# A change to a kernel

A Trainium2 kernel in raw Bass. Each change is traced through the code before it is run; then its result is given, and at the end why.

## The inputs

From the reference program:

~~~python
D_MODEL = 1024
BATCH = 1
SEQ = 256
DEPTH = 2
N_MEM = 256
EPS = 1e-6
NEG_INF = -1e30
MOBA_HEADS = 8
MOBA_HEAD_DIM = 64
MOBA_WIDTH = MOBA_HEADS * MOBA_HEAD_DIM
MOBA_BLOCK = 256
MOBA_TOPK = 3
MOBA_Q_CHUNK = 32
ROPE_THETA = 10000.0
SSM_WIDTH = 512
SSM_GROUP = 16
SSM_GROUPS = SSM_WIDTH // SSM_GROUP
SSM_STATE = 64
DT_MIN = 1e-3
DT_MAX = 1e-1
GDN_HEADS = 4
GDN_HEAD_DIM = 128
GDN_WIDTH = GDN_HEADS * GDN_HEAD_DIM
GDN_CONV = 4
GDN_CHUNK = 64
XA_HEADS = 4
XA_HEAD_DIM = 128
XA_WIDTH = XA_HEADS * XA_HEAD_DIM
D_FF = 2816
N_EXPERTS = 8
TOP_K = 2
N_DENSE = (DEPTH + 1) // 2
N_MOE = DEPTH // 2
N_BRANCH = 3
IN_SIZES = (MOBA_WIDTH, MOBA_WIDTH, MOBA_WIDTH,
            SSM_WIDTH,
            GDN_WIDTH, GDN_WIDTH, GDN_WIDTH,
            GDN_HEADS, GDN_HEADS,
            GDN_WIDTH,
            D_MODEL, D_MODEL, D_MODEL)
D_IN = 3 * MOBA_WIDTH + SSM_WIDTH + 4 * GDN_WIDTH + 2 * GDN_HEADS + N_BRANCH * D_MODEL
~~~

The reference program's inputs, by name, type and shape:

~~~text
x: float32 [1, 256, 1024]
mem: float32 [1, 256, 1024]
positions: int32 [1, 256]
norm_mix: float32 [2, 1024]
w_in: float32 [2, 1024, 7176]
ssm_a_re: float32 [2, 32, 64]
ssm_a_im: float32 [2, 32, 64]
ssm_log_dt: float32 [2, 32]
ssm_b_re: float32 [2, 32, 64, 16]
ssm_b_im: float32 [2, 32, 64, 16]
ssm_c_re: float32 [2, 32, 16, 64]
ssm_c_im: float32 [2, 32, 16, 64]
ssm_d: float32 [2, 512]
ssm_w_glu: float32 [2, 512, 2048]
gdn_conv: float32 [2, 4, 1536]
gdn_a_log: float32 [2, 4]
gdn_dt_bias: float32 [2, 4]
gdn_norm: float32 [2, 128]
w_up_moba: float32 [2, 512, 1024]
w_up_gdn: float32 [2, 512, 1024]
w_out: float32 [2, 1024, 1024]
norm_xa: float32 [2, 1024]
norm_mem: float32 [2, 1024]
xa_wq: float32 [2, 1024, 512]
xa_wk: float32 [2, 1024, 512]
xa_wv: float32 [2, 1024, 512]
xa_wo: float32 [2, 512, 1024]
norm_ffn: float32 [2, 1024]
ffn_w_gate: float32 [1, 1024, 2816]
ffn_w_up: float32 [1, 1024, 2816]
ffn_w_down: float32 [1, 2816, 1024]
moe_w_router: float32 [1, 1024, 8]
moe_w_gate: float32 [1, 8, 1024, 2816]
moe_w_up: float32 [1, 8, 1024, 2816]
moe_w_down: float32 [1, 8, 2816, 1024]
norm_final: float32 [1024]
~~~

## The kernel

This version passes the check below. Parts that the changes do not touch are left out, as marked.

~~~python
import math
from contextlib import ExitStack
import concourse.bass as bass
from concourse import mybir
def hybrid_trunk(nc: bass.Bass, x_d, mem_d, positions_d, norm_mix_d, w_in_d, a_re_d, a_im_d, log_dt_d,
                 b_re_d, b_im_d, c_re_d, c_im_d, ssm_d_d, w_glu_d, conv_d, a_log_d, dt_bias_d,
                 gdn_norm_d, w_up_moba_d, w_up_gdn_d, w_out_d, norm_xa_d, norm_mem_d, wq_d, wk_d, wv_d,
                 wo_d, norm_ffn_d, ffn_gate_d, ffn_up_d, ffn_down_d, router_d, moe_gate_d, moe_up_d,
                 moe_down_d, norm_final_d, out_d):
    F32 = mybir.dt.float32
    I32 = mybir.dt.int32
    ALU = mybir.AluOpType
    ACT = mybir.ActivationFunctionType
    AX = mybir.AxisListType
    P = 128
    SEQ, D = x_d.shape[1], x_d.shape[2]
    DEPTH = w_in_d.shape[0]
    NT = SEQ // P
    KD = D // P
    W = w_up_moba_d.shape[1]
    KW = W // P
    EPS = 1e-6
    NEG = -1e30
    MH, MD = 8, 64
    GH, GD, GL = 4, 128, 64
    NCHUNK = SEQ // GL
    XH, XD = 4, 128
# ... lines 28 to 40 left out
    NSLOT = 3
# ... lines 42 to 48 left out
    NLATE = 3
# ... lines 50 to 68 left out
    U_U, U_Q, U_CONV, U_LATE = 0, 1, 11 - NLATE, 14 - NLATE
    U_GLU, U_UPM, U_WK, U_WV, U_UPG, U_OUT, U_WQ, U_WO = 14, 16, 17, 18, 19, 20, 22, 23
    NUNIT = 24
    GRP, NGRP = 1024, 6
# ... lines 73 to 92 left out
    with ctx:
# ... lines 94 to 97 left out
        def over(name, shape, at):
            return nc.alloc_sbuf_tensor_at(name, shape, mybir.dt.float32r, offset=at)
        def sem(name):
            return ctx.enter_context(nc.semaphore(name))
# ... lines 102 to 117 left out
        hT_at = next_at()
        hT = sb("hT", [P, KD, SEQ])
        memT = sb("memT", [P, KD, SEQ])
        qk_at = next_at()
# ... lines 122 to 131 left out
        phase_at = next_at()
# ... lines 133 to 135 left out
        h_tok = gates[:, :, :].rearrange("p t n -> p (t n)")[:, 2 * D:4 * D].rearrange("p (t n) -> p t n", t=NT)
# ... lines 137 to 150 left out
        before = sb("before", [P, P])
# ... lines 152 to 173 left out
        ss, rstd = st[:, 0:2], st[:, 2:4]
# ... lines 175 to 231 left out
        xnT = rx.take(KD, SEQ)
        memnT = hT[:, :, :]
        mem_tok = merged
        xkT = gates[:, 0, 0:D].rearrange("p (h n) -> p h n", h=XH)
        x_v = gates[:, 0, D:2 * D].rearrange("p (m n) -> p m n", m=NT)
        xqT = rx.take(XH, SEQ)
        xp = [rx.take(NT, SEQ) for _ in range(XH)]
# ... lines 239 to 245 stand in the diff
        f_act = [rf.take(FC) for _ in range(NT)]
        rf.take(2 * KD * P + 2 * FC // P * SEQ)
        r_log = rf.take(NT, NE)
# ... lines 249 to 270 left out
        MIX = 4
# ... lines 272 to 275 left out
        split = [split_mix[:, i] for i in range(MIX)] + [split_end[:, i] for i in range(NGRP - MIX)]
        op_at = NT * 3 * FC
        assert op_at + 2 * KD * SEQ + 2 * FC // P * SEQ <= end_at and rf.at <= end_at
        fx = over("fx", [P, 2, KD, SEQ], phase_at + 4 * op_at)
# ... lines 280 to 287 left out
        HI, LO = 0, 1
# ... lines 289 to 300 left out
        phase_r = over("phase_r", [P, 8 * GRP], phase_at)
        h_lo = merged_r[HI]
        def h_hi(k):
            return m_r[HI][:, k, :] if k < KD // 2 else half_r(3)[:, (k - KD // 2) * SEQ:(k - KD // 2 + 1) * SEQ]
        UNIT_HI = ([half_r(i) for i in (0, 1, 2, 4)]
                   + [phase_r[:, i * GRP:(i + 1) * GRP] for i in (0, 1, 2, 4)]
                   + [phase_r[:, i * GRP:(i + 1) * GRP] for i in (3, 5, 6, 7)]
                   + [half_r(i) for i in (0, 1, 2, 4)]
                   + [half_r(3), half_r(5), merged_flat[:, 0:GRP], merged_flat[:, GRP:2 * GRP]]
                   + [half_r(i) for i in (0, 1, 2, 4)]
# ... lines 311 to 318 stand in the diff
            at = (j % NSLOT) * SLOT + i * GRP
            return ring_r[:, at:at + GRP]
        def conv_tmp(c, t):
            return gates[:, t, 3 * 512 + c * 512:3 * 512 + (c + 1) * 512]
        gain_bc = gates[:, :, :].rearrange("p t n -> p (t n)")[:, 5 * D:6 * D]
        B = [ctx.enter_context(nc.psum_tensor(f"bank{i}", [P, 512], F32)) for i in range(8)]
# ... lines 325 to 327 left out
        slot_full = [sem(f"slot_full{s}") for s in range(NSLOT)]
        piece_full = [slot_full[0], slot_full[1], sem("piece_full2"), slot_full[2]]
        split_hi, split_lo, split_used = sem("split_hi"), sem("split_lo"), sem("split_used")
# ... lines 331 to 336 left out
        norm_sq, norm_ss, norm_h, norm_ps, hT_ready = sem("norm_sq"), sem("norm_ss"), sem("norm_h"), sem("norm_ps"), sem("hT_ready")
# ... lines 338 to 363 left out
        diag_ready, row_rstd_ps = sem("diag_ready"), sem("row_rstd_ps")
        og_ss, og_rs, og_ready, og_ps = sem("og_ss"), sem("og_rs"), sem("og_ready"), sem("og_ps")
# ... lines 366 to 373 stand in the diff
        matrix_ready, he_ps, sm_ps, sm_ready, ye_ready, sc_ps, sc_used = (
            sem(n) for n in ("matrix_ready", "he_ps", "sm_ps", "sm_ready", "ye_ready", "sc_ps",
                             "sc_used"))
        gu_th, gu_a, act_ready, act_tr, actT_ready, y_added = (
            sem(n) for n in ("gu_th", "gu_a", "act_ready", "act_tr", "actT_ready", "y_added"))
        fin_ready = sem("fin_ready")
        NNORM = 3 * DEPTH + 1
        def multiplied(l, j):
            if j == U_U:
                return ws_ready, 2 * l + 2
            if j < U_GLU:
                return fill_ready, NFILL * l + 2 * (j - U_Q) + 2
            return {U_UPM: (up_ps, 8 * l + 4), U_GLU: (glu_ps, 4 * l + 2), U_GLU + 1: (glu_ps, 4 * l + 4),
                    U_UPG: (up_ps, 8 * l + 8), U_OUT: (wo_ps, 4 * l + 2), U_OUT + 1: (wo_ps, 4 * l + 4),
                    U_WK: (xk_ps, 6 * l + 2), U_WV: (xk_ps, 6 * l + 4), U_WQ: (xk_ps, 6 * l + 6),
                    U_WO: (xo_ps, 4 * l + 4)}[j]
        def slot(j):
# ... lines 391 to 397 stand in the diff
        F_LATE = 2 * (U_LATE - U_Q)
        F_CONV = 2 * (U_CONV - U_Q)
        NEVAC = NFILL - 4
        def unit_splits(l):
# ... lines 402 to 408 stand in the diff
            return 6 * NCH - 2 + i if isinstance(c, int) and c == NCH - 1 else c * 6 + (8 + i)
        def gu_buf(c, i):
            return i + 2 if isinstance(c, int) and c == 0 else i
        def down_buf(c, i):
            return i if isinstance(c, int) and c == NCH - 1 else 4 + i
        def raw_group(s, i):
            return ring[:, s * SLOT + i * GRP:s * SLOT + (i + 1) * GRP]
        def full_at(l, c, s, e=0):
            return slot_after_chunk(l, e, 0, s) + (c - s) * (48 // NSLOT)
# ... lines 418 to 487 left out
        def _(sp):
            x_v_ = x_d[0].rearrange("(t p) n -> p t n", p=P)
            sp.dma_start(x[:, :, :], x_v_).then_inc(x_in, 16)
            def load(pieces, l, j):
                for src, at, width in pieces:
                    n = src.shape[2]
                    dst = slot(j)[:, 0:4096].rearrange("p (k w) -> p k w", w=width)[:, :, at:at + n]
                    sp.dma_start(dst, src).then_inc(slot_full[j % NSLOT], 16)
            def layer_units(l):
                for j, pieces in enumerate(mixer_units(l)):
                    if j >= NSLOT:
                        sp.wait_ge(*multiplied(l, j - NSLOT))
                    elif l > 0:
                        sp.wait_ge(split_lo, 6 * NCH * (experts_before(l) - 1) + UNIT_SPLITS * l + down_at((9, 10, 8)[j], 1) + 1)
# ... lines 502 to 504 left out
            def dense_chunks(l):
# ... lines 506 to 510 left out
                def gate_up(c, s):
                    gu = ring[:, s * SLOT:s * SLOT + 4096].rearrange("p (k b f) -> p k b f", b=2, f=FC)
                    sp.dma_start(gu[:, :, 0, :], gate[c]).then_inc(slot_full[s], 16)
                    sp.dma_start(gu[:, :, 1, :], up[c]).then_inc(slot_full[s], 16)
                def down_(c, s):
                    sp.dma_start(ring[:, s * SLOT + 4096:(s + 1) * SLOT].rearrange("p (k n) -> p k n", n=D),
                                 down[c]).then_inc(slot_full[s], 16)
                def step(c, s):
# ... lines 519 to 523 left out
                    elif not i or c + 1 < NCH:
                        sp.wait_ge(split_lo, gu_at(c + 1 - NSLOT, 3) + (first + 1))
                    if not i or c + 1 < NCH:
                        gate_up(c + 1, (s + 1) % NSLOT)
                    if not i or c >= NSLOT:
                        sp.wait_ge(split_lo, down_at(c - NSLOT, 1) + (first + 1))
# ... lines 530 to 541 left out
            def expert_pieces(l):
# ... lines 543 to 547 left out
                def place_for(kind, n, c):
                    i = piece_at[kind, n, c]
                    if i >= NPIECE:
                        sp.wait_ge(split_lo, first + piece_end[i - NPIECE])
                    else:
                        sp.wait_ge(*multiplied(l, (U_OUT + 1, U_WQ, U_WQ, U_WO)[i]))
# ... lines 554 to 588 left out
        def _(pool):
# ... lines 590 to 703 left out
            for i in range(2):
                for t in range(NT):
                    pool.indirect_dma_start(h_rows_d, bass.IndirectOffsetOnAxis(row_at[:, i, t:t + 1], 0),
                                            h_tok[:, t, :], None).then_inc(rows_in, 16)
# ... lines 708 to 724 left out
        def _(act):
# ... lines 726 to 740 left out
            def squares(src, t, scratch, sums):
                nc.scalar.activation(scratch[:, :, :].rearrange("p k n -> p (k n)")[:, t * D:(t + 1) * D],
                                     src[:, t, :], ACT.Square, accum_out=sums[:, t:t + 1]).then_inc(norm_sq, 1)
            def sum_squares(src, n, scratch=None, sums=ss, out=rstd, tiles=range(NT)):
                for t in tiles:
                    squares(src, t, h_tok if scratch is None else scratch, sums)
                act.wait_ge(norm_sq, NT * (n + 1))
                link(nc.scalar.activation(sums, sums, ACT.Ln, scale=1.0 / D, bias=eps_col[:, 0:1]))
                nc.scalar.activation(out, sums, ACT.Exp, scale=-0.5).then_inc(norm_ss, 1)
# ... lines 750 to 763 left out
            def split_group(at, buf, s, i):
                if not (isinstance(at, int) and at < NGRP):
                    act.wait_ge(split_used, at - (NGRP - 1))
                nc.scalar.activation(split[buf][:, HI, :], raw_group(s, i), ACT.Copy).then_inc(split_hi, 1)
            def unit_split_hi(l, j, groups):
                for i in groups:
                    m = FIRST_SPLIT[j] + i
                    if i == 0:
                        act.wait_ge(slot_full[j % NSLOT], slot_after_unit(l, j))
                    if j == U_LATE + 3:
                        act.wait_ge(split_used, unit_splits(l) + FIRST_SPLIT[U_LATE + 1] + i + 1)
                    if j == U_GLU:
                        act.wait_ge(split_used, unit_splits(l) + i + 1)
                    if j == U_GLU + 1:
                        act.wait_ge(fill_ready, NFILL * (l + 1))
                    if j == U_UPM:
# ... lines 780 to 786 stand in the diff
                s = k % NPIECE
                if i == 0:
                    act.wait_ge(piece_full[s], piece_base(l, s) + piece_sum[k])
                if j >= NBUF:
                    act.wait_ge(split_used, splits_before(l) + j - NBUF + 1)
                nc.scalar.activation(split_e[j % NBUF][:, HI, :], ring[:, s * PIECE + i * HGRP:s * PIECE + (i + 1) * HGRP],
                                     ACT.Copy).then_inc(split_hi, 1)
            act.wait_ge(consts, 1)
            nc.scalar.activation(params[:, 3 * P - 1:3 * P], ident[:, 0:1], ACT.Copy)
            act.wait_ge(par_ps, 1)
            nc.scalar.activation(params[:, 0:P], B[0][:, 0:P], ACT.Copy).then_inc(par_ready, 1)
# ... lines 798 to 801 left out
            nc.scalar.activation(params[:, P:2 * P + 8], B[2][:, 0:P + 8], ACT.Copy).then_inc(par_ready, 1)
# ... lines 803 to 842 left out
            for l in range(DEPTH):
# ... lines 844 to 860 left out
                for f in range(4, F_LATE):
# ... lines 862 to 872 left out
                    else:
                        nc.scalar.activation(conv_tmp(u - U_CONV, t), B[t][:, :], ACT.Copy).then_inc(fill_evac, 1)
                    if i % NQ == 0 and i // NQ + 1 < NQ:
                        table(l, i // NQ + 1)
                    if i == 7:
                        nc.scalar.activation(m_r[HI][:, :, :], hT[:, 0:KD // 2, :], ACT.Copy).then_inc(x_hi, 1)
                        nc.scalar.activation(half_r(3), hT[:, KD // 2:KD, :].rearrange("p k n -> p (k n)"),
                                             ACT.Copy).then_inc(x_hi, 1)
# ... lines 881 to 907 left out
                for i in range(4):
                    act.wait_ge(mtr_ps, 4 * l + i + 1)
                    dst = (mqT, mkT)[i // 2][:, :, (i % 2) * P:(i % 2 + 1) * P]
                    nc.scalar.activation(dst, B[4 + i][:, :].rearrange("p (k n) -> p k n", n=P),
                                         ACT.Copy).then_inc(mtr_ready, 1)
# ... lines 913 to 923 left out
                def moba_pT(h):
# ... lines 925 to 928 left out
                    nc.scalar.activation(mpT[h % 2], B[4 + h % 2][:, 0:3 * P], ACT.Copy).then_inc(ms_pT, 1)
                def moba_oT(j):
                    act.wait_ge(ms_o, MH * l + 2 * j + 2)
                    nc.scalar.activation(m_r[HI][:, j, :], B[6 + j % 2][:, 0:SEQ], ACT.Copy).then_inc(x_hi, 1)
# ... lines 933 to 950 left out
                def keys_copy(b):
                    act.wait_ge(xk_ps, 6 * l + b + 1)
                    nc.scalar.activation(xkT[:, 2 * b:2 * b + 2, :], B[3 if b else 2][:, :].rearrange("p (c n) -> p c n", n=SEQ),
                                         ACT.Copy).then_inc(xk_sb, 1)
                def values_copy(b):
                    act.wait_ge(xk_ps, 6 * l + 2 + b + 1)
                    nc.scalar.activation(x_v[:, b, :], B[2 + b][:, :], ACT.Copy).then_inc(xk_sb, 1)
# ... lines 958 to 968 left out
                act.wait_ge(split_used, unit_splits(l) + FIRST_SPLIT[U_UPM])
# ... lines 970 to 1006 left out
                for t in range(NT):
                    act.wait_ge(kv_ps, 4 * l + t + 1)
                    nc.scalar.activation(k_tok[:, t], B[4 + t][:, :].rearrange("p (h n) -> p h n", h=GH),
                                         ACT.Copy).then_inc(kv_evac, 1)
# ... lines 1011 to 1015 left out
                for k in range(6):
                    for t in range(NT):
                        n = (6 * l + k) * NT + t
                        act.wait_ge(w_ps, n + 1)
                        nc.scalar.activation(W_lvl[:, t], B[t][:, 0:GH * GL].rearrange("p (h n) -> p h n", h=GH),
                                             ACT.Copy).then_inc(w_evac, 1)
# ... lines 1022 to 1036 left out
                for c in range(NCHUNK):
                    rows_ = slice((c % 2) * GL, (c % 2 + 1) * GL)
                    act.wait_ge(o_ps, NCHUNK * l + c + 1)
                    nc.scalar.activation(o_tok[rows_, c // 2], B[5 + c % 2][rows_, :].rearrange("p (h n) -> p h n", h=GH),
                                         ACT.Copy).then_inc(o_evac, 1)
                    if c == 2:
                        norm_factor(0)
                for t in range(NT):
# ... lines 1045 to 1048 left out
                    nc.scalar.activation(g_r[HI][:, :, t * P:(t + 1) * P], B[4 + t][:, :].rearrange("p (k n) -> p k n", n=P),
                                         ACT.Copy).then_inc(x_hi, 1)
# ... lines 1051 to 1053 left out
                for b in range(4):
                    act.wait_ge(mg_ps, 4 * l + b + 1)
                    nc.scalar.activation(merged_r[HI][:, 2 * b:2 * b + 2, :], B[4 + b][:, :].rearrange("p (c n) -> p c n", n=SEQ),
                                         ACT.Copy).then_inc(x_hi, 1)
                unit_split_hi(l, U_OUT + 1, range(4))
                if l % 2 == 1:
                    act.dma_start(gain_bc, norm_ffn_d[l:l + 1, :].to_broadcast([P, D])).then_inc(gain_in, 16)
                n = 2 + 3 * l
# ... lines 1062 to 1067 stand in the diff
                                         ACT.Copy).then_inc(xk_sb, 1)
                def xa_exp(h):
                    act.wait_ge(xs_neg, XH * l + h + 1)
# ... lines 1071 to 1074 left out
                    last.then_inc(xs_exp, 1)
                def xa_pT(h):
                    n_ = XH * l + h
                    act.wait_ge(xs_tr, n_ + 1)
                    if n_ >= 2:
                        act.wait_ge(xs_o, n_ - 1)
                    nc.scalar.activation(xpT[h % 2], B[4 + h % 2][:, :].rearrange("p (c n) -> p c n", n=SEQ),
# ... lines 1082 to 1088 stand in the diff
                    if 1 <= s <= XH:
                        xa_pT(s - 1)
                    if s >= 2:
                        xa_oT(s - 2)
                n = 3 + 3 * l
                if l == DEPTH - 1:
                    act.dma_start(gain_out, norm_final_d.rearrange("(a n) -> a n", a=1).to_broadcast([P, D])).then_inc(gain_in, 16)
# ... lines 1096 to 1102 stand in the diff
                    piece_hi("u", 0, 0, 0)
                if l % 2 == 0:
                    for b in range(4):
                        act.wait_ge(norm_ps, 4 * n + b + 1)
                        for i in range(2):
                            k = 2 * b + i
# ... lines 1109 to 1117 stand in the diff
                    squares(x[:, :, :], 0, h_tok, ss)
                    evac_norm(n, hT[:, :, :], gain_ffn, l * KD, hT_ready, range(2, 4))
                    act.wait_ge(xo_used, 4 * (l + 1))
                    sum_squares(x[:, :, :], n, tiles=range(1, NT))
# ... lines 1122 to 1124 left out
                g0 = splits_before(l)
                if l % 2 == 0:
                    def tail(c):
                        for t in range(NT):
                            act.wait_ge(act_tr, c * NT + (base + t + 1))
                            nc.scalar.activation(f_actT[:, HI, :, t * P:(t + 1) * P],
                                                 B[2 + t][:, 0:2 * P].rearrange("p (k n) -> p k n", n=P),
                                                 ACT.Copy).then_inc(actT_hi, 1)
                    def gate_up_hi(c, s):
                        act.wait_ge(slot_full[s], full_at(l, c, s))
                        for i in range(4):
                            split_group(gu_at(c, i) + g0, gu_buf(c, i), s, i)
# ... lines 1137 to 1144 stand in the diff
                                split_group(down_at(c - 1, i) + g0, down_buf(1, i), (s - 1) % NSLOT, 4 + i)
                        act.wait_ge(split_used, gu_at(c, 3) + (g0 + 1))
                        for t in range(NT):
                            if not (head and l == 0):
# ... lines 1149 to 1151 left out
                    for i in range(2):
                        c = NCH - 1
                        split_group(down_at(c, i) + g0, down_buf(c, i), c % NSLOT, 4 + i)
                    tail(NCH - 1)
                    act.wait_ge(y_added, 4 * (l // 2 + 1))
                else:
                    def take_gathered(n):
                        act.wait_ge(he_ps, n + 1)
                        for b in range(2):
                            nc.scalar.activation(fx_e[n % 2][:, HI, 4 * b:4 * b + 4, :],
                                                 B[6 + b][:, :].rearrange("p (k n) -> p k n", n=P),
                                                 ACT.Copy).then_inc(fx_hi, 1)
                    def take_y(n):
                        act.wait_ge(split_used, g0 + group_at["d", n, NFULL, 0] + 1)
# ... lines 1166 to 1170 left out
                    def tail_hi(n, c):
                        kt = (FW if c < NFULL else FC) // P
                        act.wait_ge(act_tr, base + chunk_at(n, c) + 1)
                        nc.scalar.activation(f_actT_e[:, HI, 0:kt, :],
                                             B[3][:, 0:kt * P].rearrange("p (k n) -> p k n", n=P),
                                             ACT.Copy).then_inc(actT_hi, 1)
                    def gate_tanh_(n, c):
                        w = FW if c < NFULL else FC
                        act.wait_ge(split_used, g0 + group_at["g", n, c, 1] + 1)
# ... lines 1180 to 1182 left out
                    def one_pass(p):
                        n0 = p * NE
                        take_gathered(n0)
                        for e in range(NE):
                            n = n0 + e
                            for c in range(NFULL + 1):
# ... lines 1189 to 1198 left out
                                if c == 3 and scattered(n):
                                    act.wait_ge(sm_ps, scatter_turn(n) + 1)
                                    nc.scalar.activation(scatter_m, B[6][:, 0:2 * P], ACT.Copy).then_inc(sm_ready, 1)
# ... lines 1202 to 1222 left out
        def _(dve):
# ... lines 1224 to 1235 left out
            def split_rest(at, buf, s, i):
                dve.wait_ge(split_hi, at + 1)
                V.tensor_tensor(split[buf][:, LO, :], raw_group(s, i), split[buf][:, HI, :].bitcast(F32),
                                ALU.subtract).then_inc(split_lo, 1)
            def unit_split_lo(l, j, groups):
# ... lines 1241 to 1247 stand in the diff
                V.tensor_tensor(split_e[j % NBUF][:, LO, :], ring[:, s * PIECE + i * HGRP:s * PIECE + (i + 1) * HGRP],
                                split_e[j % NBUF][:, HI, :].bitcast(F32), ALU.subtract).then_inc(split_lo, 1)
            c_ = [s5c[:, i, :] for i in range(14)]
# ... lines 1251 to 1288 left out
            for l in range(DEPTH):
# ... lines 1290 to 1304 left out
                def h_rest(half):
                    dve.wait_ge(x_hi, XS * l + X_H + half + 1)
                    ks = slice(half * (KD // 2), (half + 1) * (KD // 2))
                    hi = m_r[HI][:, :, :].rearrange("p k n -> p (k n)") if half == 0 else half_r(3)
                    V.tensor_tensor(h_lo[:, ks, :].rearrange("p k n -> p (k n)"), hT[:, ks, :].rearrange("p k n -> p (k n)"),
                                    hi.bitcast(F32), ALU.subtract).then_inc(x_lo, 1)
# ... lines 1311 to 1332 left out
                for f in range(4):
                    c, t = f // 2, f % 2
                    dve.wait_ge(fill_ready, NFILL * l + f + 1)
                    src = B[t][:, :].rearrange("p (h c n) -> p h c n", c=2, n=MD // 2)
# ... lines 1337 to 1573 left out
                for k in range(6):
                    for t in range(NT):
# ... lines 1576 to 1580 left out
                        V.tensor_tensor(v, v, B[4 + t][:, :], ALU.subtract).then_inc(xz_ready, 1)
# ... lines 1582 to 1616 left out
                def turned_rest(t):
                    dve.wait_ge(x_hi, XS * l + X_G + t + 1)
                    at = slice(t * P, (t + 1) * P)
                    V.tensor_tensor(g_r[LO][:, :, at], B[4 + t][:, :].rearrange("p (k n) -> p k n", n=P),
                                    g_r[HI][:, :, at].bitcast(F32), ALU.subtract).then_inc(x_lo, 1)
# ... lines 1622 to 1639 left out
                for b in range(4):
                    dve.wait_ge(x_hi, XS * l + X_MG + b + 1)
                    V.tensor_tensor(merged_r[LO][:, 2 * b:2 * b + 2, :], B[4 + b][:, :].rearrange("p (c n) -> p c n", n=SEQ),
                                    merged_r[HI][:, 2 * b:2 * b + 2, :].bitcast(F32), ALU.subtract).then_inc(x_lo, 1)
# ... lines 1644 to 1654 left out
                def xa_max(h):
                    o = slice(NT * h, NT * (h + 1))
                    dve.wait_ge(xs_ps, XH * l + h + 1)
                    link(V.tensor_reduce(x_mx[:, o], B[X_BANK[h]][:, :].rearrange("p (t n) -> p t n", t=NT), AX.X, ALU.max))
                    V.tensor_tensor(x_nm[:, o], x_mx[:, o], x_neg, ALU.mult).then_inc(xs_neg, 1)
                def xa_norm(h):
                    o = NT * h
                    dve.wait_ge(xs_exp, XH * l + h + 1)
                    link(V.reciprocal(x_rs[:, o:o + NT], x_rs[:, o:o + NT]))
# ... lines 1664 to 1675 stand in the diff
                else:
                    piece_lo("g", 0, 0, 0)
                    piece_lo("g", 0, 0, 1)
                def ffn_rest(b):
                    dve.wait_ge(*((fx_hi, 3 * fx_before(l) + b + 1) if b < 3 else (hT_ready, 4 * (4 + 3 * l))))
                    for i in range(2):
                        k = 2 * b + i
                        last = V.scalar_tensor_tensor(fx[:, LO, k, :], B[4 + b][:, i * SEQ:(i + 1) * SEQ],
# ... lines 1684 to 1686 left out
                for i in range(4):
                    n_, t = i // 2, i % 2
                    dve.wait_ge(xo_ps, 4 * l + i + 1)
# ... lines 1690 to 1695 left out
                if l % 2 == 1:
# ... lines 1697 to 1705 left out
                    V.tensor_tensor(r_w[:, :, 0:1], r_max[:, :, 1:2], r_max[:, :, 0:1], ALU.subtract).then_inc(rl_d, 1)
# ... lines 1707 to 1751 left out
                                        ALU.mult).then_inc(rows_used, 1)
                base = acts_before(l)
                if l % 2 == 0:
# ... lines 1755 to 1763 stand in the diff
                            V.tensor_tensor(f_actT[:, LO, :, t * P:(t + 1) * P],
                                            B[2 + t][:, 0:2 * P].rearrange("p (k n) -> p k n", n=P),
                                            f_actT[:, HI, :, t * P:(t + 1) * P].bitcast(F32),
# ... lines 1767 to 1776 stand in the diff
                                    tail(c - 1)
                                if not second:
                                    split_rest(gu_at(c, i) + g0, gu_buf(c, i), s, i)
                            for i in range(2):
                                split_rest(down_at(c - 1, i) + g0, down_buf(1, i), (s - 1) % NSLOT, 4 + i)
                        for t in range(NT):
                            v = c * NT + (base + t + 1)
                            dve.wait_ge(gu_th, v)
                            V.scalar_tensor_tensor(f_a[t], f_th[t], 1.0, B[t][:, 0:FC], ALU.add, ALU.mult).then_inc(gu_a, 1)
                            dve.wait_ge(gu_a, v)
                            if not (head and l == 0):
# ... lines 1788 to 1793 stand in the diff
                        split_rest(down_at(c, i) + g0, down_buf(c, i), c % NSLOT, 4 + i)
                    tail(NCH - 1)
                    dve.wait_ge(split_used, 6 * NCH * (experts_before(l) + 1) + UNIT_SPLITS * (l + 1))
# ... lines 1797 to 1801 left out
                else:
# ... lines 1803 to 1839 left out
                    def tail_lo(n, c):
                        kt = (FW if c < NFULL else FC) // P
                        dve.wait_ge(actT_hi, base + chunk_at(n, c) + 1)
                        V.tensor_tensor(f_actT_e[:, LO, 0:kt, :], B[3][:, 0:kt * P].rearrange("p (k n) -> p k n", n=P),
                                        f_actT_e[:, HI, 0:kt, :].bitcast(F32), ALU.subtract).then_inc(actT_ready, 1)
# ... lines 1845 to 1849 left out
                    def times_up(n, c):
# ... lines 1851 to 1853 left out
                        dve.wait_ge(split_used, g0 + group_at[last_of_up] + 1)
                        dve.wait_ge(gu_a, v + 1)
                        dve.wait_ge(act_tr, v)
                        V.tensor_tensor(mf_act[:, 0:w], mf_a[:, 0:w], B[up_bank(n, c)][:, at:at + w],
                                        ALU.mult).then_inc(act_ready, 1)
                    g0 = splits_before(l)
# ... lines 1860 to 1920 left out
        def _(pe):
# ... lines 1922 to 1951 left out
            def arrived(l, j):
                pe.wait_ge(slot_full[j % NSLOT], slot_after_unit(l, j))
# ... lines 1954 to 1964 left out
            def tokens_out(bank, src, t, w, kt, n0):
                for k in range(kt):
                    last = mm(B[bank][:, :], src[:, k, t * P:(t + 1) * P], w[:, k, n0:n0 + 512],
                              start=k == 0, stop=k == kt - 1)
                return last
            def split_out(l, j, bank, src, t, n0, width, first, last_pass, src_ready=None):
                per_group = GRP // width
                for k in range(4 * per_group):
                    m = FIRST_SPLIT[j] + k // per_group
                    if first and k % per_group == 0:
                        pe.wait_ge(split_lo, unit_splits(l) + m + 1)
# ... lines 1976 to 1982 stand in the diff
                    if last_pass and k % per_group == per_group - 1:
                        freed.then_inc(split_used, 1)
                    last = mm(B[bank][:, :], a[HI], lo, start=False, stop=k == 4 * per_group - 1)
                return last
            for l in range(DEPTH):
# ... lines 1988 to 2035 left out
                def late_gate(f):
                    j, t = U_Q + f // 2, f % 2
                    n_ = j - U_LATE
                    bank = B[2 * (n_ % 2) + t]
# ... lines 2040 to 2043 left out
                    elif t == 0:
                        pe.wait_ge(bu_read, NS5 * (l + 1))
# ... lines 2046 to 2052 stand in the diff
                            pe.wait_ge(split_lo, unit_splits(l) + FIRST_SPLIT[j] + k // 2 + 1)
                        mm(bank[:, :], h_hi(k)[:, at], ws[k][HI], start=k == 0, stop=False)
                        if k < KD - 1:
                            mm(bank[:, :], h_hi(k)[:, at], ws[k][LO], start=False, stop=False)
                    for k in range(KD):
                        if n_ == t == 0 and k % 4 == 0:
                            pe.wait_ge(x_lo, XS * l + X_H + k // 4 + 1)
                        last = mm(bank[:, :], h_lo[:, k, at], ws[k][HI], start=False, stop=False)
                        if t == 1 and k % 2 == 1:
                            last.then_inc(split_used, 1)
                    mm(bank[:, :], h_hi(KD - 1)[:, at], ws[KD - 1][LO], start=False, stop=True).then_inc(fill_ready, 1)
# ... lines 2064 to 2116 left out
                def m_scores(h):
# ... lines 2118 to 2120 left out
                    else:
                        pe.wait_ge(fill_evac, NEVAC * l + F_LATE + 2 * (2 * (NLATE // 2) - 1) - 4 + h + 1)
# ... lines 2123 to 2134 left out
                def m_out(h):
                    n = MH * l + h
                    pe.wait_ge(ms_pT, n + 1)
                    if h >= 4 and h % 2 == 0:
                        pe.wait_ge(x_lo, XS * l + X_M + h // 2 - 1)
# ... lines 2140 to 2296 left out
                for t in range(NT):
# ... lines 2298 to 2303 left out
                    pe.wait_ge(x_lo, XS * l + X_G + t + 1)
# ... lines 2305 to 2314 left out
                for n_ in range(2):
                    for t in range(NT):
                        if n_ == 1:
                            pe.wait_ge(wo_used, 4 * l + t + 1)
                        split_out(l, U_OUT + n_, t, merged_r, t, 0, 512, t == 0, t == 1,
                                  (lambda k: XS * l + X_MG + k // 2 + 1) if n_ == t == 0 else None).then_inc(wo_ps, 1)
# ... lines 2321 to 2329 left out
                def x_scores(h):
# ... lines 2331 to 2333 left out
                    last.then_inc(xs_ps, 1)
                def x_tr(h):
                    n = XH * l + h
                    pe.wait_ge(xs_norm, n + 1)
                    if h >= 2:
                        pe.wait_ge(xs_pT, n - 1)
# ... lines 2340 to 2342 left out
                                      xp[h][:, t, m * P:(m + 1) * P], ident[:, :])
                    last.then_inc(xs_tr, 1)
                def x_out(h):
# ... lines 2346 to 2352 stand in the diff
                    last.then_inc(xs_o, 1)
                for h in range(XH):
                    x_scores(h)
                for s in range(XH + 1):
                    if s < XH:
# ... lines 2358 to 2370 stand in the diff
                pe.wait_ge(xo_used, 4 * (l + 1))
                transpose_quarter(3)
                def split_product(bank, a, w, first, last_one):
# ... lines 2374 to 2383 stand in the diff
                                                 [w[:, a, k, :] for a in (HI, LO)], kk == 0, kk == KD - 1)
                    last.then_inc(split_used, 1)
                def down_group(at, c, i, src, banks, tiles, first, last_one):
                    pe.wait_ge(split_lo, at + 1)
                    w = split[down_buf(c, i)]
                    for t, (t0, t1) in enumerate(tiles):
                        for n_ in range(2):
                            last = split_product(banks[n_][t][:, :], [src[:, a, i, t0:t1] for a in (HI, LO)],
                                                 [w[:, a, n_ * 512:(n_ + 1) * 512] for a in (HI, LO)],
# ... lines 2393 to 2404 left out
                if l % 2 == 0:
                    def at(c, t):
                        return c * NT + (base + t + 1)
                    def first_of_all(c):
                        return isinstance(c, int) and c == 0 and l == 0
                    tiles = [(t * P, (t + 1) * P) for t in range(NT)]
                    g0 = splits_before(l)
                    def flip(c):
                        for t in range(NT):
                            pe.wait_ge(act_ready, at(c, t))
                            if not first_of_all(c):
# ... lines 2416 to 2419 left out
                    def down(c, first, last_one):
                        pe.wait_ge(actT_ready, at(c, NT - 1))
                        for i in range(2):
# ... lines 2423 to 2437 stand in the diff
                    chunk(1)
                    with pe.Fori(0, NCH - 2) as r:
# ... lines 2440 to 2442 left out
                else:
# ... lines 2444 to 2450 left out
                    g0 = splits_before(l)
# ... lines 2452 to 2483 left out
                    def flip(n, c):
                        v = base + chunk_at(n, c)
                        pe.wait_ge(act_ready, v + 1)
# ... lines 2487 to 2490 left out
                    def bank_free(turn):
                        if turn >= 3:
                            n, r = divmod(turn - 3, 2 * NFULL + 1)
                            c, is_up = divmod(r, 2)
                            v = base + chunk_at(n, c) + 1
                            if c == NFULL or is_up:
                                pe.wait_ge(act_ready, v)
                            else:
                                pe.wait_ge(gu_a, v)
                    def input_group(kind, n, c, i, bank):
                        j = group_at[kind, n, c, i]
                        pe.wait_ge(split_lo, g0 + j + 1)
# ... lines 2503 to 2508 left out
                    def output_groups(n, c):
# ... lines 2510 to 2512 left out
                        for i in range(down_groups(c)):
                            j = group_at["d", n, c, i]
                            pe.wait_ge(split_lo, g0 + j + 1)
# ... lines 2516 to 2579 left out
~~~

## The check

Each version is built for the chip and then run in the instruction-level simulator with its race detector on. The run must end, and the outputs must be finite and agree with the reference within bounds. A version can fail by a data race, a semaphore race, a deadlock, NaN or inf, wrong values, a read of memory that it has not written, or a refusal by the build. The simulator fills memory that was never written with NaN and refuses most reads of bytes that still belong to an earlier tile.

## Change 1, to the kernel above

~~~diff
--- before.py
+++ after.py
@@ -239,7 +239,6 @@
         X_BANK = (2, 3, 0, 1)
         x_mx, x_nm, x_rs = (st[:, 16 + i * XH * NT:16 + (i + 1) * XH * NT] for i in range(3))
         xpT = [rx.take(NT, SEQ) for _ in range(2)]
-        x_oT = xnT[:, 0:XH, :]
         rf = Region(phase, PH)
         f_th = [rf.take(FC) for _ in range(NT)]
         f_a = [rf.take(FC) for _ in range(NT)]
@@ -311,8 +310,15 @@
                    + [half_r(i) for i in (3, 1, 2, 4)]
                    + [cv_r[:, i * GRP:(i + 1) * GRP] for i in range(3)] + [half_r(0)]
                    + [half_r(i) for i in (1, 2, 3, 4)])
-        def unit_hi(m):
-            return UNIT_HI[m]
+        x_r = [over("xo_hi", [P, XH, SEQ], phase_at), over("xo_lo", [P, XH, SEQ], qk_at + 4 * (6 * NT * W + 3 * D))]
+        wo_even = over("wo_even", [P, 4 * GRP], qk_at)
+        wo_mem = over("wo_mem", [P, 2 * GRP], hT_at + 4 * KD * SEQ)
+        wo_gate = over("wo_gate", [P, GRP], qk_at + 4 * (6 * NT * W + 4 * D))
+        wo_phase = over("wo_phase", [P, GRP], phase_at + 4 * 6 * GRP)
+        WO_HI = [[wo_even[:, i * GRP:(i + 1) * GRP] for i in range(4)],
+                 [wo_mem[:, 0:GRP], wo_mem[:, GRP:2 * GRP], wo_gate[:, :], wo_phase[:, :]]]
+        def unit_hi(l, m):
+            return UNIT_HI[m] if m < len(UNIT_HI) else WO_HI[l % 2][m - len(UNIT_HI)]
         def unit_raw(j, i):
             return slot(j)[:, i * GRP:(i + 1) * GRP]
         def unit_lo(j, i):
@@ -366,8 +372,8 @@
         x_hi, x_lo = sem("x_hi"), sem("x_lo")
         mg_ready, mg_ps, wo_ps, wo_used = sem("mg_ready"), sem("mg_ps"), sem("wo_ps"), sem("wo_used")
         memn_ready, xk_ps, xk_sb = sem("memn_ready"), sem("xk_ps"), sem("xk_sb")
-        xs_ps, xs_neg, xs_exp, xs_norm, xs_tr, xs_pT, xs_o, xs_oT = (
-            sem(n) for n in ("xs_ps", "xs_neg", "xs_exp", "xs_norm", "xs_tr", "xs_pT", "xs_o", "xs_oT"))
+        xs_ps, xs_neg, xs_exp, xs_norm, xs_tr, xs_pT, xs_o = (
+            sem(n) for n in ("xs_ps", "xs_neg", "xs_exp", "xs_norm", "xs_tr", "xs_pT", "xs_o"))
         xo_ps, xo_used = sem("xo_ps"), sem("xo_used")
         rl_ps, rl_d, rl_e, comb_ready = (sem(n) for n in ("rl_ps", "rl_d", "rl_e", "comb_ready"))
         gain_in, h_gain, place_ready = (sem(n) for n in ("gain_in", "h_gain", "place_ready"))
@@ -391,7 +397,7 @@
             return ring[:, (j % NSLOT) * SLOT:(j % NSLOT) * SLOT + SLOT]
         def experts_before(l):
             return sum(experts(m) for m in range(l))
-        SPLIT_UNITS = [U_LATE + i for i in range(NLATE)] + [U_GLU, U_GLU + 1, U_UPM, U_UPG, U_OUT, U_OUT + 1]
+        SPLIT_UNITS = [U_LATE + i for i in range(NLATE)] + [U_GLU, U_GLU + 1, U_UPM, U_UPG, U_OUT, U_OUT + 1, U_WO]
         FIRST_SPLIT = {j: 4 * i for i, j in enumerate(SPLIT_UNITS)}
         UNIT_SPLITS = 4 * len(SPLIT_UNITS)
         NFILL = 2 * (U_GLU - U_Q)
@@ -402,7 +408,7 @@
             return 6 * NCH * experts_before(l) + UNIT_SPLITS * l
         def splits_before(l):
             return unit_splits(l) + UNIT_SPLITS
-        X_H, X_M, X_G, X_MG, XS = 0, 2, 6, 6 + NT, 10 + NT
+        X_H, X_M, X_G, X_MG, X_XO, XS = 0, 2, 6, 6 + NT, 10 + NT, 10 + NT + XH
         def gu_at(c, i):
             return i if isinstance(c, int) and c == 0 else c * 6 + (i - 2)
         def down_at(c, i):
@@ -780,7 +786,7 @@
                         act.wait_ge(split_used, unit_splits(l) + FIRST_SPLIT[U_GLU] + i + 1)
                     if j == U_OUT + 1:
                         act.wait_ge(split_used, unit_splits(l) + FIRST_SPLIT[U_UPG] + 4)
-                    nc.scalar.activation(unit_hi(m), unit_raw(j, i), ACT.Copy).then_inc(split_hi, 1)
+                    nc.scalar.activation(unit_hi(l, m), unit_raw(j, i), ACT.Copy).then_inc(split_hi, 1)
             def piece_hi(kind, n, c, i):
                 l = DEPTH - 1
                 j, k = group_at[kind, n, c, i], piece_at[kind, n, c]
@@ -1062,6 +1068,7 @@
                 evac_norm(n, xnT, gain_xa, l * KD, hT_ready)
                 act.wait_ge(wo_used, 4 * (l + 1))
                 sum_squares(x[:, :, :], n)
+                unit_split_hi(l, U_WO, range(4))
                 for b in range(2):
                     act.wait_ge(xk_ps, 6 * l + 4 + b + 1)
                     nc.scalar.activation(xqT[:, 2 * b:2 * b + 2, :], B[b][:, :].rearrange("p (c n) -> p c n", n=SEQ),
@@ -1082,7 +1089,7 @@
                                          ACT.Copy).then_inc(xs_pT, 1)
                 def xa_oT(h):
                     act.wait_ge(xs_o, XH * l + h + 1)
-                    nc.scalar.activation(x_oT[:, h, :], B[6 + h % 2][:, 0:SEQ], ACT.Copy).then_inc(xs_oT, 1)
+                    nc.scalar.activation(x_r[HI][:, h, :], B[6 + h % 2][:, 0:SEQ], ACT.Copy).then_inc(x_hi, 1)
                 for s in range(XH + 2):
                     if s < XH:
                         xa_exp(s)
@@ -1096,7 +1103,7 @@
                 if l % 2 == 0:
                     act.wait_ge(slot_full[0], slot_after_chunk(l, 0, 0, 0))
                     for i in range(4):
-                        split_group(splits_before(l) + gu_at(0, i), gu_buf(0, i), 0, i)
+                        nc.scalar.activation(split[gu_buf(0, i)][:, HI, :], raw_group(0, i), ACT.Copy).then_inc(split_hi, 1)
                 else:
                     piece_hi("g", 0, 0, 0)
                     piece_hi("g", 0, 0, 1)
@@ -1109,9 +1116,17 @@
                             last = nc.scalar.activation(fx[:, HI, k, :], B[4 + b][:, i * SEQ:(i + 1) * SEQ], ACT.Copy,
                                                         scale=gain_ffn[:, l * KD + k:l * KD + k + 1])
                         last.then_inc(*((fx_hi, 1) if b < 3 else (hT_ready, 4)))
+                    act.wait_ge(slot_full[1], full_at(l, 1, 1))
+                    g0 = splits_before(l)
+                    for i in range(2):
+                        split_group(gu_at(1, i) + g0, gu_buf(1, i), 1, i)
                     act.wait_ge(xo_used, 4 * (l + 1))
-                    sum_squares(x[:, :, :], n)
+                    for t in range(NT):
+                        squares(x[:, :, :], t, h_tok, ss)
+                    split_group(gu_at(1, 2) + g0, gu_buf(1, 2), 1, 2)
+                    sum_squares(x[:, :, :], n, tiles=())
                     halve_rstd(n)
+                    split_group(gu_at(1, 3) + g0, gu_buf(1, 3), 1, 3)
                 else:
                     evac_norm(n, hT[:, :, :], gain_ffn, l * KD, hT_ready, range(2))
                     act.wait_ge(xo_used, 4 * l + 3)
@@ -1137,8 +1152,8 @@
                     def chunk(c, s):
                         head = isinstance(c, int) and c == 0
                         second = isinstance(c, int) and c == 1
-                        if not second:
-                            gate_up_hi(c + 1 if head else c, (s + 1) % NSLOT if head else s)
+                        if not head and not second:
+                            gate_up_hi(c, s)
                         if not head:
                             tail(c - 1)
                             for i in range(2):
@@ -1241,7 +1256,7 @@
                 for i in groups:
                     m = FIRST_SPLIT[j] + i
                     dve.wait_ge(split_hi, unit_splits(l) + m + 1)
-                    V.tensor_tensor(unit_lo(j, i), unit_raw(j, i), unit_hi(m).bitcast(F32), ALU.subtract).then_inc(split_lo, 1)
+                    V.tensor_tensor(unit_lo(j, i), unit_raw(j, i), unit_hi(l, m).bitcast(F32), ALU.subtract).then_inc(split_lo, 1)
             def piece_lo(kind, n, c, i):
                 j, s = group_at[kind, n, c, i], piece_at[kind, n, c] % NPIECE
                 dve.wait_ge(split_hi, splits_before(DEPTH - 1) + j + 1)
@@ -1664,12 +1679,21 @@
                     for t in range(NT):
                         last = V.tensor_scalar(xp[h][:, t, :], xp[h][:, t, :], x_rs[:, o + t:o + t + 1], None, ALU.mult)
                     last.then_inc(xs_norm, 1)
+                def xa_rest(h):
+                    dve.wait_ge(x_hi, XS * l + X_XO + h + 1)
+                    V.tensor_tensor(x_r[LO][:, h, :], B[6 + h % 2][:, 0:SEQ], x_r[HI][:, h, :].bitcast(F32),
+                                    ALU.subtract).then_inc(x_lo, 1)
+                unit_split_lo(l, U_WO, range(4))
                 xa_max(0)
                 xa_max(1)
                 for h in range(XH):
                     if h + 2 < XH:
                         xa_max(h + 2)
                     xa_norm(h)
+                    if h >= 2:
+                        xa_rest(h - 2)
+                xa_rest(2)
+                xa_rest(3)
                 if l % 2 == 0:
                     for i in range(4):
                         split_rest(splits_before(l) + gu_at(0, i), gu_buf(0, i), 0, i)
@@ -1755,9 +1779,11 @@
                     n = 3 + 3 * l
                     ffn_rest(2)
                     ffn_rest(3)
+                    g0 = splits_before(l)
+                    for i in range(3):
+                        split_rest(gu_at(1, i) + g0, gu_buf(1, i), 1, i)
                     dve.wait_ge(norm_ss, n + 1)
                     link(V.scalar_tensor_tensor(sq_rstd, rstd, 0.5, rstd, ALU.mult, ALU.mult))
-                    g0 = splits_before(l)
                     def tail(c):
                         for t in range(NT):
                             dve.wait_ge(actT_hi, c * NT + (base + t + 1))
@@ -1767,10 +1793,7 @@
                                             ALU.subtract).then_inc(actT_ready, 1)
                     def chunk(c, s):
                         head = isinstance(c, int) and c == 0
-                        if head:
-                            for i in range(4):
-                                split_rest(gu_at(1, i) + g0, gu_buf(1, i), 1, i)
-                        else:
+                        if not head:
                             second = isinstance(c, int) and c == 1
                             for i in range(4):
                                 if i == 3:
@@ -1788,6 +1811,8 @@
                                 dve.wait_ge(act_tr, c * NT + (base + t + 1 - NT))
                             V.scalar_tensor_tensor(f_act[t], f_a[t], sq_rstd[:, t:t + 1], B[t][:, FC:2 * FC],
                                                    ALU.mult, ALU.mult).then_inc(act_ready, 1)
+                        if head:
+                            split_rest(gu_at(1, 3) + g0, gu_buf(1, 3), 1, 3)
                     chunks_of_expert(dve, chunk, 2)
                     for i in range(2):
                         c = NCH - 1
@@ -1976,7 +2001,7 @@
                     if src_ready is not None:
                         pe.wait_ge(x_lo, src_ready(k))
                     at = (k % per_group) * width + n0
-                    hi, lo = (v[:, at:at + 512] for v in (unit_hi(m), unit_lo(j, k // per_group)))
+                    hi, lo = (v[:, at:at + 512] for v in (unit_hi(l, m), unit_lo(j, k // per_group)))
                     a = [src[v][:, k, t * P:(t + 1) * P] for v in (HI, LO)]
                     mm(B[bank][:, :], a[LO], hi, start=k == 0, stop=False)
                     freed = mm(B[bank][:, :], a[HI], hi, start=False, stop=False)
@@ -2046,7 +2071,7 @@
                     if n_ == t == 0:
                         pe.wait_ge(x_hi, XS * l + X_H + 2)
                     at = slice(t * P, (t + 1) * P)
-                    ws = [[v[:, (k % 2) * 512:(k % 2 + 1) * 512] for v in (unit_hi(FIRST_SPLIT[j] + k // 2), unit_lo(j, k // 2))]
+                    ws = [[v[:, (k % 2) * 512:(k % 2 + 1) * 512] for v in (unit_hi(l, FIRST_SPLIT[j] + k // 2), unit_lo(j, k // 2))]
                           for k in range(KD)]
                     for k in range(KD):
                         if t == 0 and k % 2 == 0:
@@ -2346,7 +2371,7 @@
                     n = XH * l + h
                     pe.wait_ge(xs_pT, n + 1)
                     if h >= 2:
-                        pe.wait_ge(xs_oT, n - 1)
+                        pe.wait_ge(x_lo, XS * l + X_XO + h - 1)
                     for m in range(NT):
                         last = mm(B[6 + h % 2][:, 0:SEQ], x_v[:, m, h * XD:(h + 1) * XD], xpT[h % 2][:, m, :],
                                   start=m == 0, stop=m == NT - 1)
@@ -2358,13 +2383,11 @@
                         x_tr(s)
                     if s >= 1:
                         x_out(s - 1)
-                pe.wait_ge(xs_oT, XH * (l + 1))
-                arrived(l, U_WO)
-                w = slot(U_WO)[:, 0:4096].rearrange("p (k w) -> p k w", w=D)
                 for i in range(4):
                     if i >= 2:
                         pe.wait_ge(xo_used, 4 * l + i - 1)
-                    tokens_out(i % 2, x_oT, i % 2, w, KW, (i // 2) * 512).then_inc(xo_ps, 1)
+                    split_out(l, U_WO, i % 2, x_r, i % 2, (i // 2) * 512, D, i == 0, i == 3,
+                              (lambda k: XS * l + X_XO + k + 1) if i == 0 else None).then_inc(xo_ps, 1)
                     if i > 0:
                         pe.wait_ge(xo_used, 4 * l + i)
                         transpose_quarter(i - 1)
@@ -2374,10 +2397,12 @@
                     mm(bank, a[HI], w[HI], start=first, stop=False)
                     mm(bank, a[HI], w[LO], start=False, stop=False)
                     return mm(bank, a[LO], w[HI], start=False, stop=last_one)
-                def gate_up_group(at, c, i, src, banks, tiles):
+                def gate_up_group(at, c, i, src, banks, tiles, bank_free=None):
                     pe.wait_ge(split_lo, at + 1)
                     w = split[gu_buf(c, i)].rearrange("p a (k n) -> p a k n", n=512)
-                    for bank, (t0, t1) in zip(banks, tiles):
+                    for n_, (bank, (t0, t1)) in enumerate(zip(banks, tiles)):
+                        if bank_free is not None:
+                            bank_free(n_)
                         for k in range(2):
                             kk = 2 * i + k
                             last = split_product(bank[:, :], [src[:, a, kk, t0:t1] for a in (HI, LO)],
@@ -2423,15 +2448,14 @@
                             down_group(g0 + down_at(c, i), NCH - 1 if last_one else 0, i, f_actT, [[B[4], B[5]], [B[6], B[7]]],
                                        tiles, first, last_one)
                     def chunk(c):
-                        if not first_of_all(c):
-                            pe.wait_ge(act_ready, at(c, NT - 1) - NT)
                         head = isinstance(c, int) and c == 0
                         for i in range(4):
                             if i == 1 and not head:
                                 flip(c - 1)
                             if head:
                                 pe.wait_ge(fx_ready, 4 * (l // 2) + i + 1)
-                            gate_up_group(g0 + gu_at(c, i), c, i, fx, B[0:2], tiles)
+                            gate_up_group(g0 + gu_at(c, i), c, i, fx, B[0:2], tiles,
+                                          (lambda t: pe.wait_ge(act_ready, at(c, t) - NT)) if i == 0 and not first_of_all(c) else None)
                         if not head:
                             down(c - 1, isinstance(c, int) and c == 1, False)
                     chunk(0)
~~~

### Trace

1. Hunks in order.
 - `x_oT` goes.
 - `x_r`, `wo_even`, `wo_mem`, `wo_gate`, `wo_phase` and `WO_HI` arrive as overlays; `unit_hi` takes `l`.
 - Semaphore `xs_oT` goes.
 - `U_WO` joins `SPLIT_UNITS`; `X_XO` is added and `XS` grows by XH.
 - ACT: callers pass `l`; it splits U_WO, writes `x_r[HI]`, drops `split_group`'s wait for chunk 0, and moves chunk 1's four gate/up splits before `chunk`.
 - DVE: U_WO remainders, `xa_rest`, chunk 1 remainders moved.
 - PE: x_out waits on `x_lo`, Wo runs through `split_out`, and chunk start waits per bank.

2. Counts. There were 3+6=9 split units, so `UNIT_HI` has 36 entries. U_WO gets FIRST_SPLIT 36, so `m - len(UNIT_HI)` is 0..3. UNIT_SPLITS is 40, and the formulas that use it follow. Per layer, `x_hi` and `x_lo` count 2+4+2+4+4=16, and XS = 10+2+4 = 16. X_XO = 12 starts where X_MG's four end. The counts agree.

3. Wo product. In `split_out(l, U_WO, i % 2, x_r, i % 2, (i // 2) * 512, D, ...)`, width 1024 gives per_group 1, so k runs 0..3 and `at` is 0 or 512; the slice ends at 1024 = GRP. The U_WO load is `(k w)` with w=D, so raw group k is row block k, the same operand as the old `w[:, k, ...]`. Bank and token tile are as before. `first` is i==0, so all four `split_lo` and `x_lo` values are waited for on pass 0. On pass 3 each `freed` adds one: split_used 37, 38, 39, 40 in layer 0.

4. U_WO source. Slot is 23%3=2. ACT waits `slot_full[j % NSLOT]` at i==0; DVE follows by `split_hi`, PE by `split_lo`. The lo group overwrites the raw group in place after the hi copy, which `split_hi` orders. SP's reuse waits `xo_ps, 4l+4`, the last pass. The removed `arrived(l, U_WO)` is covered.

5. Hi places, layer 0. NT*W = 1024 = GRP and the qk span is 6*NT*W, so `wo_even` takes its first four pieces; the place of `half_r` is left out. U_OUT uses half 0, and U_OUT+1 halves 1..4. Could PE still read them? ACT writes U_WO after `act.wait_ge(wo_used, 4 * (l + 1))`, which follows every U_OUT product. Closed.

6. Hi places, layer 1. `wo_mem` is 2*1024 floats, exactly memT's KD*SEQ=2048, if memT follows hT. Layer 1 is the last user of memT, and its keys and values are copied (`xk_ps`) before. `wo_phase` starts at float 6144. rx holds xnT 2048, xqT 1024, xp 4*512, xpT 2*512, ending at 6144 if xnT starts at phase_at. `wo_gate` at gates float 4D lies between h_tok (2D..4D) and gain_bc (5D..6D). The places of gates and `split_e` are left out, so the full non-overlap in layer 1 rests on unseen lines.

7. `x_r[LO]` sits at 3D of the gates, the second half of h_tok. Does the squares scratch hit it? The n=2+3l squares finish on ACT (`norm_sq` waited) before any `x_hi` of the heads, so DVE writes later. The n=3+3l squares for t=1 come after `xo_used 4(l+1)`, after all Wo reads. In the odd layer, tile 0's early squares write 2D..3D only. Ordered. `x_r[HI]` at phase floats 0..1023 replaces x_oT's bytes. fx starts at 1536, so early quarter evacuation does not meet it; f_th and f_a use 0..1023 only after chunk 0's products.

8. Banks 6 and 7. ACT reads B[6+h%2] and raises `x_hi`; DVE's `xa_rest` waits it and reads the same bank, so the two reads are apart. PE's x_out(h) for h>=2 waits `x_lo, XS*l + X_XO + h - 1`: for h=2 that is rest(0), for h=3 rest(1). `transpose_quarter` into the banks comes after pass 0, which waited for all four rests. The Trainium skill's PSUM page makes any two engines on one bank and quadrant a collision, and each pair here has a wait between. `xa_rest` has one PSUM and one SBUF input, within that page's limit.

9. Heads, deadlock test. DVE order: max 0, 1; max 2, norm 0; max 3, norm 1; norm 2, rest 0; norm 3, rest 1; rest 2, 3. rest 0 needs ACT oT(0) at s=2, which needs x_out(0) at PE s=1, which needs pT(0); none needs norm 3. rest 1 needs oT(1) at ACT s=3, x_out(1) at PE s=2, fine. x_out(2) follows x_tr(3), norm 3 and rest 0; x_out(3) needs rest 1. It drains.

10. Score banks. Pass 0 writes bank 0, last read by head 2's exp; x_tr(2) waited its norm. Bank 1 likewise through x_tr(3). The removed `xs_oT` wait loses nothing.

11. Chunk 0 splits without a wait. `split_group` at 40..43 would wait 35..38; 37 and 38 need Wo's last pass, which needs DVE, which stands at those remainders: a cycle, avoided by the direct copy. What protects buffers 2..5? The old waits, 31..34, concerned units before Wo, implied by `wo_used`. xkT and x_v are dead since ACT passed `xs_o` for head 3. WO_HI[0] is pieces 0..3 from qk_at; if split_mix began at qk_at, buffers 2 and 3 would be pieces 4, 5 and gates 0..2D, clear of it. split_mix's place is left out.

12. Chunk 1 splits. `at` = 44..47 waits split_used 39, 40, 41, 42. Under the placement of step 11, buffer 0 covers pieces 0, 1 (freed at 38) and buffer 1 pieces 2, 3 (freed at 40), both covered. Buffer 2 is freed by chunk 0 group 0 (41), buffer 3 by group 1 (42). The numbers fit exactly.

13. Can ACT hang there? Waits 39 and 40 follow the fourth `norm_ps`, which PE reaches after all Wo passes. `slot_full[1]` may include down(1); even the wait of gate_up(2) behind it, `xo_ps 4l+4`, is already met. Wait 41 needs PE group 0: `split_lo` 41 and `fx_ready` 1, both from DVE work preceding its wait for `split_hi` 47. Wait 42 needs group 1, likewise. `norm_ss` comes between, and DVE waits for it only after its third remainder; PE needs neither. `squares` runs once per tile, so `norm_sq` reaches NT*(n+1) with `tiles=()`.

14. Fourth remainder. DVE does it after head's t loop, which needs ACT's tanh after split_used 44, which needs groups 0..3 only. ACT issues hi(1,3) before its `chunk(0)`. Order on `split_lo` stays 45, 46, 47, 48, then down(0) at 49. `gate_up_hi` now serves c>=2 only; chunk 1 is not split twice.

15. PE's per-bank wait. For c=1, t=0: `act_ready >= 2+0+1-2 = 1`; t=1: 2. DVE's f_act[t] product is the last reader of B[t], after tanh and f_a. Only i==0 passes the lambda, before each bank's first product with start. With c=r+2 the wait is one chunk back per tile, and c=10 takes the same expression. `at` in the lambda is the outer function. Sound.

16. Weighing. No printed line gives a fault. The riskiest access is chunk 1's early write into buffers 0 and 1, possibly over `wo_even`; `act.wait_ge(split_used, at - (NGRP - 1))` at 39 and 40 closes it. What remains is unseen overlay placement, mainly `split_e` in layer 1. The forecast is that the version passes.

Verdict before the run: it passes the check (chance of passing: 84 in 100).

### Result

The version passed the check. It also gave the right result on a Trainium2 chip.

## Why change 1 passed

A near version failed with a data race:

~~~text
RaceCondition: Single-core race (core 0)
WRITE(fx_51) without proper synchronization with prior op READ(xo_lo_72) which is PE instruction #1515, but this WRITE is only synchronized with PE instructions through #1506.
Prior Instruction I-10355 :  PE Matmult out=[dt.float32@bank1_set:[[512, 128], [1, 512]]] in=[dt.float32r@wo_even_73_set+2560:[[4096, 128], [1, 512]], dt.float32r@xo_lo_72_set+640:[[1024, 128], [1, 128]]] start_tensor_calc=False stop_tensor_calc=False tile_size=(128, 128) tile_position=(0, 0) 
[cut]
~~~

From that version to this one:

~~~diff
--- before.py
+++ after.py
@@ -311,5 +311,5 @@
                    + [cv_r[:, i * GRP:(i + 1) * GRP] for i in range(3)] + [half_r(0)]
                    + [half_r(i) for i in (1, 2, 3, 4)])
-        x_r = [over("xo_hi", [P, XH, SEQ], phase_at), over("xo_lo", [P, XH, SEQ], phase_at + 4 * XH * SEQ)]
+        x_r = [over("xo_hi", [P, XH, SEQ], phase_at), over("xo_lo", [P, XH, SEQ], qk_at + 4 * (6 * NT * W + 3 * D))]
         wo_even = over("wo_even", [P, 4 * GRP], qk_at)
         wo_mem = over("wo_mem", [P, 2 * GRP], hT_at + 4 * KD * SEQ)
~~~

The place most easily broken is where the Wo input's remainder, `xo_lo`, lies while PE still multiplies it. ACT starts evacuating transposed, gain-scaled quarters into `fx` after `norm_ps`, and PE issues `transpose_quarter(i - 1)` between Wo passes, so an early quarter's write is ordered with earlier passes, not the last ones.

`fx` starts at phase float 2*3*256 = 1536. `xo_hi` takes 0 to 1023, clear of it. The passing line puts `xo_lo` at `qk_at + 4 * (6 * NT * W + 3 * D)`, outside the phase area. There h_tok's tile 1 squares come after `act.wait_ge(xo_used, 4 * (l + 1))`, when every Wo pass is done.

The near version had `phase_at + 4 * XH * SEQ`, floats 1024 to 2047, so heads 2 and 3 lay under `fx[:, HI, 0:2, :]`. The message's read, `xo_lo_72_set+640` with `wo_even_73_set+2560` into bank1, is k = 2, tile 1, columns from 512: Wo's last pass, at phase float 1664, inside `fx[:, HI, 0, :]`. The write is likely ACT's copy of quarter 0; the message cuts it, and why its order reaches #1506 is not shown. The deciding rule, that a write must be ordered after each read of its bytes, comes from the message.

The trace in hindsight. The forecast was right. Step 7 decided it: it placed `x_r[LO]` at 3D of the gates, ordered both squares writes around it, and kept `x_r[HI]` below fx's 1536. Step 16 named chunk 1's early write over `wo_even` as riskiest; the near version failed elsewhere, at a place step 7 had covered. Steps 6, 11 and 12 rested on unprinted addresses of the gates, `split_mix` and `split_e`; the pass settles those overlaps for the simulator, and the right result on the chip agrees. The counts 37 to 40, 39 to 42 and `split_lo` 45 to 49 recount as written.

To carry over. When a change overlays a new operand on a shared area, compute its span against every buffer written there while its last reader still runs, and find the wait that orders that write after the reader's last pass, not its first.
